# A change to a kernel

A Trainium2 kernel in raw Bass. Each change is traced through the code before it is run; then its result is given, and at the end why.

## The inputs

From the reference program:

~~~python
D_MODEL = 2048
BATCH = 1
SEQ = 256
DEPTH = 1
CHUNK = 64
HEAD_DIM = 64
A_Q_HEADS = D_MODEL // 2 // HEAD_DIM
A_KV_HEADS = A_Q_HEADS // 8
A_GROUP = A_Q_HEADS // A_KV_HEADS
A_WINDOW = 128
A_WINDOW_CHUNKS = A_WINDOW // CHUNK
B_HEADS = D_MODEL // 2 // HEAD_DIM
B_LEFT_CHUNKS = 8
B_REL_CLIP = 256
T5_BUCKETS = 32
T5_MAX_DIST = 128
D_FF = -(-8 * D_MODEL // (3 * 256)) * 256
A_QW = A_Q_HEADS * HEAD_DIM
A_KVW = A_KV_HEADS * HEAD_DIM
B_W = B_HEADS * HEAD_DIM
IN_COLS = A_QW + 2 * A_KVW + 3 * B_W + 2 * D_MODEL
EPS = 1e-6
NEG = -1e30
kernel_name = 'hybrid_swa_sink_chunk_relbias_block'
_drawn_inputs = setup_inputs
def setup_inputs(seed: int = 0) -> dict:
    key = jax.random.key(seed)
    ks = jax.random.split(key, 17)
    def nrm(k, shape, scale):
        return jax.random.normal(k, shape, jnp.float32) * scale
    return {
        'x': nrm(ks[0], (BATCH, SEQ, D_MODEL), 1.0),
        'norm_mix_g': 1.0 + nrm(ks[1], (DEPTH, D_MODEL), 0.02),
        'w_in': nrm(ks[2], (DEPTH, D_MODEL, IN_COLS), D_MODEL ** -0.5),
        'q_norm_a': 1.0 + nrm(ks[3], (DEPTH, HEAD_DIM), 0.02),
        'k_norm_a': 1.0 + nrm(ks[4], (DEPTH, HEAD_DIM), 0.02),
        'sink_a': nrm(ks[5], (DEPTH, A_Q_HEADS), 1.0),
        't5_bias': nrm(ks[6], (T5_BUCKETS, A_Q_HEADS), 0.3),
        'q_norm_b': 1.0 + nrm(ks[7], (DEPTH, HEAD_DIM), 0.02),
        'k_norm_b': 1.0 + nrm(ks[8], (DEPTH, HEAD_DIM), 0.02),
        'rel_bias_b': nrm(ks[9], (DEPTH, B_HEADS, 2 * B_REL_CLIP + 1), 0.3),
        'w_branch_a': nrm(ks[10], (DEPTH, A_QW, D_MODEL), A_QW ** -0.5),
        'w_branch_b': nrm(ks[11], (DEPTH, B_W, D_MODEL), B_W ** -0.5),
        'w_out': nrm(ks[12], (DEPTH, D_MODEL, D_MODEL), D_MODEL ** -0.5),
        'norm_ffn_g': 1.0 + nrm(ks[13], (DEPTH, D_MODEL), 0.02),
        'w_ffn_gate': nrm(ks[14], (DEPTH, D_MODEL, D_FF), D_MODEL ** -0.5),
        'w_ffn_up': nrm(ks[15], (DEPTH, D_MODEL, D_FF), D_MODEL ** -0.5),
        'w_ffn_down': nrm(ks[16], (DEPTH, D_FF, D_MODEL), D_FF ** -0.5),
    }
def setup_inputs(seed=0):
    import zlib
    import numpy as np
    out = dict(_drawn_inputs(seed))
    spreads = {}
    factors = {'norm_mix_g': 8.0,
     'q_norm_a': 8.0,
     'k_norm_a': 8.0,
     'sink_a': 8.0,
     'q_norm_b': 8.0,
     'k_norm_b': 8.0,
     'norm_ffn_g': 3.788}
    for name, (base, spread) in spreads.items():
        noise = np.random.default_rng([zlib.crc32(name.encode()), seed]).standard_normal(out[name].shape)
        drawn = base * np.exp(spread * noise) if base else spread * noise
        out[name] = __import__('jax').numpy.asarray(drawn.astype(out[name].dtype))
    for name, factor in factors.items():
        out[name] = (out[name] * factor).astype(out[name].dtype)
    return out
~~~

## The kernel

This version passes the check below. Parts that the changes do not touch are left out, as marked.

~~~python
from contextlib import ExitStack
import numpy as np
import concourse.bass as bass
from concourse import mybir
F32 = mybir.dt.float32
F32R = mybir.dt.float32r
ACT = mybir.ActivationFunctionType
ALU = mybir.AluOpType
AX = mybir.AxisListType
P = 128
COLS = 512
GROUP = COLS // P
HD = 64
PIECE_KT = 2
CHUNK_KT = 4
RAW_SLOTS = 4
SPLIT_SLOTS = 4
BIAS_SLOTS = 4
FF_BLOCKS = 4
DMA_RING = 2048
UNIT_KT = 4
UNIT = UNIT_KT * COLS
HI_SLOTS = 4
LO_SLOTS = 3
QUAD_SLOTS = 6
Q_STEPS = 48
B_STEPS = 24
B_QUADS = 5
EPS = 1e-6
NEG = -1e30
# ... lines 31 to 37 stand in the diff
    def __init__(self, kind, n, weight, row0, col0, cols, kts, lhs, kt0, pair):
        self.kind = kind
        self.n = n
        self.first = n == 0
        self.weight, self.row0, self.col0, self.cols = weight, row0, col0, cols
        self.kts, self.pieces = kts, kts // PIECE_KT
        self.lhs, self.kt0 = lhs, kt0
        self.pair = pair
        self.piece0 = 0
        self.chunk0 = 0
        self.set = None
        self.slot = 0
        self.done = 0
        self.prev = self.before = None
def plan(d, qa, kva, qb):
    kt = d // P
    kb = qa // P
    jobs = []
    turn = [0]
    def job(kind, n, weight, row0, col0, cols, kts, lhs, kt0, pair=None):
        if pair is None:
            pair = turn[0]
            turn[0] ^= 1
        jobs.append(Job(kind, n, weight, row0, col0, cols, kts, lhs, kt0, pair))
        return jobs[-1]
    b0 = qa + 2 * kva
    ga0 = b0 + 3 * qb
    job("qk", 0, "w_in", 0, 0, COLS, kt, "x", 0)
    job("kv", 0, "w_in", 0, qa, 2 * kva, kt, "x", 0)
    front = len(jobs)
    for n in range(2, d // COLS):
        job("ga", n, "w_in", 0, ga0 + n * COLS, COLS, kt, "x", 0, 0)
    for n in range(2):
        job("gb", n, "w_in", 0, ga0 + d + n * COLS, COLS, kt, "x", 0, 0)
    after = len(jobs)
# ... lines 73 to 95 left out
        j.before = last_of.get(j.pair)
# ... lines 97 to 110 left out
class Panel:
    def __init__(self, n, kind, col, kts, prev):
        self.n, self.kind, self.col, self.kts, self.prev = n, kind, col, kts, prev
# ... lines 114 to 119 left out
    def add_products(self):
# ... lines 121 to 123 left out
        rest = self.kts // UNIT_KT - 2
# ... lines 125 to 201 left out
def plan_panels(kt, ff_cols, d_cols, first_index, first_n):
    last_out = single("out", d_cols - 1, kt)
    panels = []
    def panel(kind, col, kts):
        panels.append(Panel(first_n + len(panels), kind, col, kts, panels[-1] if panels else None))
# ... lines 207 to 220 left out
    for p in panels:
        short = p.kind == "down" and p.col == 0 and p.kts < kt
# ... lines 223 to 261 left out
        p = load.panel
        return {"11": lambda: p.unit["M4"].index - 0.5, "12": lambda: p.unit["M7"].index,
                "22": lambda: p.index("M3", "M7"), "21": lambda: p.unit["M4"].index}.get(
                    load.name, lambda: p.unit[load.name].index)()
    for load in loads:
        slot = min(range(slots), key=lambda i: first_free[i] if held[i] is None else last_use(held[i]))
        load.slot = slot
        if held[slot] is not None:
            load.freed = ("sum", held[slot].panel) if held[slot].name == "11" else ("lo", last_use(held[slot]))
        held[slot] = load
        count[slot] += 1
        load.panel.slot[load.name] = slot
        load.panel.landed[load.name] = 16 * count[slot]
    freed = [("sum", load.panel) if load.name == "11" else ("lo", last_use(load)) for load in held]
    return loads, freed
def bucket_runs(buckets=32, max_dist=128):
    rel = np.arange(REL) - ORIGIN
    nb = buckets // 2
    exact = nb // 2
    n = np.abs(rel)
    large = exact + (np.log(np.maximum(n, 1) / exact) / np.log(max_dist / exact) * (nb - exact)).astype(np.int32)
    bucket = ((rel > 0) * nb + np.where(n < exact, n, np.minimum(large, nb - 1))).tolist()
    rising = [ORIGIN + 1, exact - 1, nb + 1, exact - 1]
    runs, i = [], 0
    while i < REL:
        if i == rising[0]:
            runs.append(tuple(rising))
            i += rising[1]
            continue
        count = next((c for c in range(1, REL - i) if bucket[i + c] != bucket[i]), REL - i)
        runs.append((i, count, bucket[i], 1))
# ... lines 293 to 299 stand in the diff
    NB = D // COLS
    QA, QB = w_branch_a.shape[1], w_branch_b.shape[1]
    KVA = (w_in.shape[2] - QA - 3 * QB - 2 * D) // 2
    HA = QA // HD
    KVH = KVA // HD
    PAIRS = QA // P
    NATT = 2 * PAIRS
    NH = COLS // HD
    NG = 2 * KT + 4
    HP = P // 2
    assert T == 2 and KVA == P and QA == QB and t5_heads.shape[0] == HA and S == 4 * HD
    jobs, after_branch = plan(D, QA, KVA, QB)
    PIECES = jobs[-1].piece0 + jobs[-1].pieces
    Q0 = jobs[2].piece0 - Q_STEPS
    HALVES = ((("qk", 1), ("qk", 2)), (("qk", 3), ("qk", 4)), (("qk", 5), ("v", 1)),
              (("ga", 0), ("ga", 1)))
    first_v, heads = plan_heads(KT, HALVES, Q0)
    q_units = [u for panel in heads for u in panel.order]
    q_loads, q_freed = plan_loads(q_units, [2 * RAW_SLOTS + 2 * slot + 2 for slot in range(RAW_SLOTS)] + [0, 1])
    last_q_slots = dict(zip(q_units[-10:], ((2, 2), (1, 0), (0, 1), (2, 2), (1, 0), (0, 1), (2, 2), (1, 0), (0, 1), (2, 2))))
    q_hi_free, q_lo_free = plan_splits(q_units, 0, Q0, 0, q_units[-8:], None, last_q_slots)
    B0 = after_branch.piece0 - B_STEPS
    gates, branches = plan_branch(KT, QA // P, B0, len(heads))
    b_units = [u for panel in branches for u in panel.order]
    b_loads, b_freed = plan_loads(b_units, [B0 - 2 * RAW_SLOTS + 2 * slot + 2 for slot in range(RAW_SLOTS)] + [B0 + 1])
    last_slots = dict(zip(b_units[-4:], ((3, 1), (2, 0), (0, 2), (3, 0))))
    b_hi_free, b_lo_free = plan_splits(b_units, B0, B0, B0 + 4, (), B0 + 4, last_slots)
    third_out, outs = plan_out(KT, len(heads) + len(branches), PIECES)
    last_out, panels = plan_panels(KT, w_ffn_gate.shape[2] // COLS, NB, PIECES + len(outs.order), outs.n + 1)
    units = outs.order + [u for panel in panels for u in panel.order]
    loads, _ = plan_loads(units, [PIECES - 2 * RAW_SLOTS + 2 * slot + 2 for slot in range(RAW_SLOTS)] + [0, 1])
# ... lines 331 to 335 left out
    assert PIECES % SPLIT_SLOTS == 0 and jobs[2].piece0 % SPLIT_SLOTS == 0 and B0 % SPLIT_SLOTS == 0
# ... lines 337 to 339 left out
    with ExitStack() as ctx:
        top = [nc.sbuf_base + (-nc.sbuf_base) % 64]
        def take(nbytes):
            offset = top[0]
            top[0] += nbytes + (-nbytes) % 32
            return offset
        def at(name, shape, dt, offset):
            return nc.alloc_sbuf_tensor_at(name, shape, dt, offset=offset)
        def sb(name, shape, dt=F32):
            return at(name, shape, dt, take(int(np.prod(shape[1:])) * 4))
        def sem(name):
            return ctx.enter_context(nc.semaphore(name))
        o_raw = take(RAW_SLOTS * CHUNK_KT * COLS * 4)
        raw = at("raw", [P, RAW_SLOTS, CHUNK_KT * COLS], F32, o_raw)
        o_oT_hi = take(KT * S * 4)
        oT_hi = at("oT_hi", [P, KT, S], F32R, o_oT_hi)
        o_w_hi = take(SPLIT_SLOTS * PIECE_KT * COLS * 4)
        w_hi = at("w_hi", [P, SPLIT_SLOTS, PIECE_KT * COLS], F32R, o_w_hi)
        o_oT_lo = take(KT * S * 4)
        oT_lo = at("oT_lo", [P, KT, S], F32R, o_oT_lo)
        o_w_lo = take(SPLIT_SLOTS * PIECE_KT * COLS * 4)
        w_lo = at("w_lo", [P, SPLIT_SLOTS, PIECE_KT * COLS], F32R, o_w_lo)
        quad = [at(f"quad{i}", [P, UNIT], F32, o_raw + i * UNIT * 4) for i in range(QUAD_SLOTS - 1)]
        quad.append(at(f"quad{QUAD_SLOTS - 1}", [P, UNIT], F32, o_oT_lo))
        u_hi = [at(f"u_hi{i}", [P, UNIT], F32R, o_w_hi + (i - 1) * UNIT * 4) for i in range(HI_SLOTS - 1)]
        u_lo = [at(f"u_lo{i}", [P, UNIT], F32R, o_w_lo + (i - 1) * UNIT * 4) for i in range(LO_SLOTS)]
        assert o_raw + (QUAD_SLOTS - 1) * UNIT * 4 <= o_w_hi - UNIT * 4 and o_oT_lo + UNIT * 4 <= o_w_lo - UNIT * 4
        o_xT_hi = take(KT * S * 4)
        o_xT_lo = take(KT * S * 4)
        xT_hi = at("xT_hi", [P, KT, S], F32R, o_xT_hi)
        xT_lo = at("xT_lo", [P, KT, S], F32R, o_xT_lo)
# ... lines 371 to 386 stand in the diff
        os_lo = at("os_lo", [P, 4, COLS], F32R, o_att + 4 * COLS * 4)
        o_sums = at("o_sums", [P, 4, COLS], F32, o_att + 4 * COLS * 4)
        o_blocks = at("o_blocks", [P, 4, COLS], F32, o_att)
        b_quad = quad[0:RAW_SLOTS] + [at(f"quad_b{RAW_SLOTS}", [P, UNIT], F32, o_att + 2 * UNIT * 4)]
        u_lo_b = at("u_lo_b", [P, UNIT], F32R, o_att + 3 * UNIT * 4)
        o_v = take(T * (QB + KVA) * 4)
        v_b = at("v_b", [P, T, QB], F32, o_v)
        v_a = at("v_a", [P, T, KVA], F32, o_v + T * QB * 4)
        t5_sb = at("t5_sb", [HA, t5_heads.shape[1]], F32, o_v)
        table_sb = at("table_sb", [HA, REL], F32, o_v + t5_heads.shape[1] * 4)
        o_bias = take(BIAS_SLOTS * 2 * 2 * P * 4)
        bias = at("bias", [P, BIAS_SLOTS, 2, 2 * P], F32, o_bias)
        bias_hi = at("bias_hi", [P, UNIT], F32R, o_bias)
        still = at("still", [P, P], F32, o_bias)
        u_hi_b = at("u_hi_b", [P, UNIT], F32R, o_v + UNIT * 4)
        h = at("h", [P, T, D], F32, o_v)
        fs_hi = at("fs_hi", [P, 4, COLS], F32R, o_v)
        fs_lo = at("fs_lo", [P, 4, COLS], F32R, o_v + 4 * COLS * 4)
        fs = at("fs", [P, 4, COLS], F32, o_v + 4 * COLS * 4)
        o_gate = take(T * D * 4)
        gate_a = [at(f"gate_a{n}", [P, T, COLS], F32, o_gate + place * T * COLS * 4) for n, place in enumerate((1, 0, 2, 3))]
        ms_lo = at("ms_lo", [P, 4, COLS], F32R, o_gate)
        ms = at("ms", [P, 4, COLS], F32, o_gate)
        xs_hi = at("xs_hi", [P, 4, COLS], F32R, o_gate)
        xs_lo = at("xs_lo", [P, 4, COLS], F32R, o_gate + 4 * COLS * 4)
        xs = at("xs", [P, 4, COLS], F32, o_gate + 4 * COLS * 4)
        part = at("part", [P, T, 2 * COLS], F32, o_gate)
        o_stage = take(4 * 2 * 3 * P * 4)
        prob = at("prob", [P, 2, 2, 3 * P], F32, o_stage)
        probT = at("probT", [P, 2, 2, 3 * P], F32, o_stage + 2 * 2 * 3 * P * 4)
        side_a = at("side_a", [P, T, COLS], F32, o_stage)
        side_b = at("side_b", [P, T, COLS], F32, o_stage + T * COLS * 4)
        staged = at("staged", [P, T, COLS], F32, o_stage + 2 * T * COLS * 4)
        evac = at("evac", [P, T, COLS], F32, o_stage)
        u_hi_stage = at("u_hi_stage", [P, UNIT], F32R, o_stage)
        b_m5 = at("b_m5", [P, GROUP, P], F32, o_stage + UNIT * 4)[:]
        u_hi.append(at(f"u_hi{HI_SLOTS - 1}", [P, UNIT], F32R, o_stage + T * COLS * 4))
        o_ms_hi = take(4 * COLS * 4)
        ms_hi = at("ms_hi", [P, 4, COLS], F32R, o_ms_hi)
# ... lines 426 to 434 stand in the diff
        x_rs = sb("x_rs", [P, T])
        h_ss = sb("h_ss", [P, T, NB])
        h_sum = sb("h_sum", [P, T])
        h_ms = sb("h_ms", [P, T])
        h_warm = sb("h_warm", [P, NB])
        h_rs = sb("h_rs", [P, T])
        q_ss = sb("q_ss", [P, T * NH])
        q_ms = sb("q_ms", [P, T * NH])
        q_rs = sb("q_rs", [P, T * NH])
        top_logit = sb("top_logit", [P, 2, 4])
        minus_top = sb("minus_top", [P, 2, 4])
        row_sum = sb("row_sum", [P, 2, 4])
        sink_gap = sb("sink_gap", [P, 2, 4])
        sink_exp = sb("sink_exp", [P, 2, 4])
        denom = sb("denom", [P, 2, 4])
        inv = sb("inv", [P, 2, 4])
        assert top[0] <= nc.sbuf_usable_end
        table = nc.dram_tensor("bias_table_a", [HA, REL], F32, kind="Internal").ap()
        bank = [ctx.enter_context(nc.psum_tensor(f"bank{i}", [P, COLS], F32)) for i in range(8)]
        S_BANK, T_BANK = 4, 6
        half_w_landed = [sem(f"half_w_landed{i}") for i in range(FINE_PIECES)]
        half_hi_ready = sem("half_hi_ready")
        half_x_hi_ready = sem("half_x_hi_ready")
        half_xT_ready = sem("half_xT_ready")
        first_landed = [sem(f"first_landed{i}") for i in range(KT // PIECE_KT)]
        landed = [sem(f"landed{i}") for i in range(RAW_SLOTS)]
        early_hi_ready = sem("early_hi_ready")
        early_lo_ready = sem("early_lo_ready")
        hi_ready = sem("hi_ready")
        lo_ready = sem("lo_ready")
# ... lines 465 to 471 stand in the diff
        h_landed = sem("h_landed")
        ident_ready = sem("ident_ready")
        masks_ready = sem("masks_ready")
        gq_ready = sem("gq_ready")
        table_made = sem("table_made")
        still_ready = sem("still_ready")
        pool_step = sem("pool_step")
        dve_step = sem("dve_step")
        x_ss_ready = sem("x_ss_ready")
        x_rs_ready = sem("x_rs_ready")
        h_ss_ready = sem("h_ss_ready")
        h_sum_ready = sem("h_sum_ready")
        h_rs_ready = sem("h_rs_ready")
        x_hi_ready = sem("x_hi_ready")
        scaled_ready = sem("scaled_ready")
        scaled_hi = sem("scaled_hi")
        xT_ready = sem("xT_ready")
        heads_ready = sem("heads_ready")
        q_ss_ready = sem("q_ss_ready")
        q_rs_ready = sem("q_rs_ready")
        heads_normed = sem("heads_normed")
        turned = sem("turned")
        qk_ready = sem("qk_ready")
        v_ready = sem("v_ready")
        scores_ready = sem("scores_ready")
        scores_read = sem("scores_read")
        top_ready = sem("top_ready")
        exp_ready = sem("exp_ready")
        prob_ready = sem("prob_ready")
        prob_turned = sem("prob_turned")
        probT_ready0 = sem("probT_ready0")
# ... lines 503 to 620 left out
        x_view = x[0].rearrange("(t p) d -> p t d", p=P)
        block = ctx.enter_context(nc.Block())
        @block.sync
        def _(sp):
            out_view = out[0].rearrange("(t p) d -> p t d", p=P)
            def quad_freed(freed):
                if freed[0] == "sum":
                    sp.wait_ge(sum_ready, sums(freed[1], "Z"))
                else:
                    sp.wait_ge(lo_ready, freed[1] + 1)
            def load_chunk(j, q):
                c = j.chunk0 + q
                slot = c % RAW_SLOTS
                if c < 2 * RAW_SLOTS:
                    sp.wait_ge(lo_ready, 2 * (c - RAW_SLOTS) + 2)
                elif c < 3 * RAW_SLOTS:
                    quad_freed(q_freed[slot])
                elif c < after_branch.chunk0:
                    sp.wait_ge(lo_ready, Q_STEPS + 2 * (c - RAW_SLOTS) + 2)
                elif c < after_branch.chunk0 + RAW_SLOTS:
                    quad_freed(b_freed[slot])
                else:
                    sp.wait_ge(lo_ready, Q_STEPS + B_STEPS + 2 * (c - RAW_SLOTS) + 2)
                w = weights[j.weight]
                rows = slice(j.row0 + q * CHUNK_KT * P, j.row0 + (q + 1) * CHUNK_KT * P)
                src = w[0, rows, bass.ds(j.col0, j.cols)].rearrange("(k p) n -> p k n", p=P)
                dst = raw[:, slot, 0:CHUNK_KT * j.cols].rearrange("p (k n) -> p k n", n=j.cols)
                sp.dma_start(dst, src).then_inc(landed[slot], 16)
            def load_first(j, k):
                width = PIECE_KT * P
                cs = slice(k * width, (k + 1) * width)
# ... lines 652 to 658 stand in the diff
                    sp.dma_start(dst[:, 1], src[:, 1]).then_inc(first_landed[k], 16)
                else:
                    sp.dma_start(dst, src).then_inc(first_landed[k], 16)
            def load_bias(i):
                b, n = i % 2, i // 2
                slot = i % BIAS_SLOTS
                if i >= BIAS_SLOTS:
                    sp.wait_ge(scores_read, i - BIAS_SLOTS + 1)
                if b:
                    src, pitch, origin = rel_bias_b, rel_bias_b.shape[2], (rel_bias_b.shape[2] - 1) // 2 - ORIGIN
                    parts = ((0, 0, 4 * HD), (HP, 0, 3 * HD))
                else:
                    src, pitch, origin = table, REL, 0
                    parts = ((0, 2 * HD, 2 * HD), (HP, HD, 2 * HD))
                for p0, key0, keys in parts:
                    rows = bass.AP(src.tensor, src.offset + 2 * n * pitch + origin + p0 + key0,
                                   [[1, HP], [pitch, 2], [1, keys]])
                    sp.dma_start(bias[p0:p0 + HP, slot, :, key0:key0 + keys], rows).then_inc(bias_landed[slot], 16)
            def load_quad(load):
                panel, name, slot, freed = load.panel, load.name, load.slot, load.freed
                if freed is None and panel.stage is q_stage:
                    if slot < RAW_SLOTS:
                        sp.wait_ge(lo_ready, 2 * RAW_SLOTS + 2 * slot + 2)
                elif freed is None and panel.stage is b_stage:
                    if slot < RAW_SLOTS:
                        sp.wait_ge(lo_ready, B0 - 2 * RAW_SLOTS + 2 * slot + 2)
                    else:
                        sp.wait_ge(piece_used, B0)
                elif freed is None:
                    if slot < RAW_SLOTS:
                        sp.wait_ge(lo_ready, PIECES - 2 * RAW_SLOTS + 2 * slot + 2)
                    else:
                        sp.wait_ge(piece_used, after_branch.piece0)
# ... lines 692 to 699 left out
                elif panel.kind == "gb":
                    w, row0, col0 = w_in, load.kt0 * P, QA + 2 * KVA + 3 * QB + D + panel.col * COLS
# ... lines 702 to 713 left out
                sp.dma_start(panel.stage.quad[slot][:].rearrange("p (k n) -> p k n", n=COLS), src).then_inc(panel.stage.landed[slot], 16)
# ... lines 715 to 720 left out
            def do_job(j):
# ... lines 722 to 733 left out
                for q in range(j.pieces // 2):
# ... lines 735 to 739 left out
                    if j is jobs[1] and q == 1:
                        for t in range(T):
                            sp.dma_start(x_rows[:, t, :], x_view[:, t, :]).then_inc(rows_landed, 16)
                    i = att_step(j, 2 * q, 4)
                    if i >= 0 and i // 2 < NATT:
                        if i == 0:
                            sp.wait_ge(table_stored, 16)
                            sp.wait_ge(masks_ready, 1)
                        load_bias(i // 2)
            run(sp, do_job)
            for c, load in enumerate(loads):
                if c > 1:
                    load_quad(load)
                if c == H_AFTER:
                    sp.wait_ge(merged, NB)
                    sp.dma_start(h[:], x_view).then_inc(h_landed, 16)
# ... lines 756 to 758 left out
            sp.wait_ge(piece_used, last_gu.index("M3", "M7") + 1)
            sp.wait_ge(out_added0, 16 * (last.down - last.col))
            sp.wait_ge(out_added1, 16 * (last.down - last.col))
            sp.dma_start(part[:], out_view[:, :, cs]).then_inc(part_landed, 16)
            sp.wait_ge(tail_ready, 2)
            sp.dma_start(out_view[:, :, cs][:, :, 0:COLS], part[:, :, 0:COLS]).then_inc(out_stored, 16)
            sp.wait_ge(tail_ready, 3)
            sp.dma_start(out_view[:, 0, cs][:, COLS:], part[:, 0, COLS:]).then_inc(out_stored, 16)
            for q in range(2):
                right = slice(COLS + q * COLS // 2, COLS + (q + 1) * COLS // 2)
                sp.wait_ge(tail_ready, 4 + q)
                sp.dma_start(out_view[:, 1, cs][:, right], part[:, 1, right]).then_inc(out_stored, 16)
            sp.wait_ge(out_added0, 16 * last.down)
            sp.wait_ge(out_added1, 16 * last.down)
            sp.wait_ge(out_stored, 64)
        @block.gpsimd
        def _(pool):
# ... lines 776 to 786 left out
            for first, count, bucket, buckets in runs:
                src = t5_sb[:, bucket:bucket + buckets]
                nc.gpsimd.tensor_copy(table_sb[:, first:first + count],
                                      src if buckets == count else src.to_broadcast([HA, count])).then_inc(table_made, 1)
# ... lines 791 to 796 left out
            rsqrt(x_rs[:], x_ms[:], x_ss[:], D, T, x_rs_ready)
# ... lines 798 to 832 left out
            for panel in panels:
                sum_q(panel)
                if panel.i == 0:
                    store_h(NB - 1)
                    pool.wait_ge(h_sum_ready, 1)
                    rsqrt(h_rs[:], h_ms[:], h_sum[:], D, T, h_rs_ready)
# ... lines 839 to 843 left out
        def _(act):
            A = nc.scalar.activation
            def split_hi(j, k):
# ... lines 847 to 858 left out
                w = PIECE_KT * j.cols
# ... lines 860 to 865 left out
            def fine_piece_hi(j, k):
                kt = k * PIECE_KT
                dst = w_hi[:, k, 0:2 * COLS]
                src = raw[:, k // 2, k % 2 * PIECE_KT * COLS:(k % 2 + 1) * PIECE_KT * COLS]
                act.wait_ge(x_landed[k], 16)
                A(xT_hi[:, kt, :], x_turned[:, kt, :], ACT.Copy, scale=g_col[:, kt:kt + 1]).then_inc(half_x_hi_ready, 1)
                act.wait_ge(half_w_landed[k], 16)
                A(dst[:, 0:COLS], src[:, 0:COLS], ACT.Copy).then_inc(half_hi_ready, 1)
                A(xT_hi[:, kt + 1, :], x_turned[:, kt + 1, :], ACT.Copy, scale=g_col[:, kt + 1:kt + 2]).then_inc(x_hi_ready, 1)
                act.wait_ge(first_landed[k], 16)
                A(dst[:, COLS:], src[:, COLS:], ACT.Copy).then_inc(hi_ready, 1)
            def gained_to_hi(i):
                act.wait_ge(x_landed[i], 16)
                for c in range(2):
                    kt = 2 * i + c
                    ins = A(xT_hi[:, kt, :], x_turned[:, kt, :], ACT.Copy, scale=g_col[:, kt:kt + 1])
# ... lines 882 to 894 left out
            def turned_to_heads(n, kind, col):
# ... lines 896 to 898 left out
                for t in range(T):
                    if kind == "kv":
                        dst, kvs = kT_a[:, :, tokens(t)], KVH
                        scale = g_col[:, 2 * KT + 1:2 * KT + 2]
                    else:
# ... lines 904 to 908 left out
                        else:
                            scale = g_col[:, 2 * KT + 3:2 * KT + 4]
                    A(dst, bank[T_BANK + t][:, 0:kvs * P].rearrange("p (k s) -> p k s", k=kvs), ACT.Copy,
                      scale=scale).then_inc(qk_ready, 1)
            def head_out(n, t, src):
                if n:
                    act.wait_ge(heads_normed, n)
                cols = src.shape[1]
# ... lines 917 to 945 left out
                    copy_probT(i + 1)
            def gate_out(j):
                gate, ready = (gate_a, ga_ready) if j.kind == "ga" else (gate_b, gb_ready)
                act.wait_ge(piece_used, j.piece0 + j.pieces)
                out_of_psum(j, lambda t: gate[j.n][:, t, :], slice(0, COLS)).then_inc(ready, 1)
            def follow(j, k, pieces):
                if j.kind in ("ga", "gb") and k == (1 if (j.kind, j.n) == ("ga", 1) else 3):
                    gate_out(j)
                if j.kind == "ba" and k < 2:
                    open_early_gb(k)
                if j.kind == "bb" and k == (5 if pieces > 4 else 3):
                    turned_to_hi(j, mT_hi, j.n)
                if j.kind == "bb" and j.n == 2 and k == 0:
                    act.wait_ge(ms_summed, 1)
                    A(ms_hi[:], ms[:], ACT.Copy).then_inc(ms_hi_ready, 1)
            def exp_scores(i):
                s = i % 2
                act.wait_ge(top_ready, i + 1)
                for e in range(2):
                    for t in range(T):
                        v = scores_of(prob[:, s], e, t)
                        q = 2 * e + t
                        A(v, v, ACT.Exp, bias=minus_top[:, s, q:q + 1],
                          accum_out=row_sum[:, s, q:q + 1]).then_inc(exp_ready, 1)
                A(sink_exp[:, s, :], sink_gap[:, s, :], ACT.Exp).then_inc(exp_ready, 1)
            def copy_probT(i):
                act.wait_ge(prob_turned, i + 1)
                A(probT[:, i % 2, 0, :], bank[T_BANK][:, 0:3 * P], ACT.Copy).then_inc(probT_ready0, 1)
            def split_o(i):
                act.wait_ge(o_summed, i + 1)
                A(oT_hi[:, (i % 2) * PAIRS + i // 2, :], out_bank(i)[:, 0:S], ACT.Copy).then_inc(o_hi, 1)
# ... lines 977 to 987 stand in the diff
                if j is after_branch:
                    do_branch()
                for k in range(j.pieces):
                    if j.prev is None and k < FINE_PIECES:
                        fine_piece_hi(j, k)
                        continue
                    if j.prev is None:
                        gained_to_hi(k)
                    split_hi(j, k)
                    if j.prev is jobs[0] and k in (3, 5):
                        t = (3, 5).index(k)
                        act.wait_ge(rows_landed, 16 * T)
                        A(x_rows[:, t, :], x_rows[:, t, :], ACT.Square,
                          accum_out=x_ss[:, t:t + 1]).then_inc(x_ss_ready, 1)
                    if j in jobs[-3:-1] and k == 3:
                        early_unit_hi(jobs[-3:-1].index(j))
                    a = att_step(j, k, SPLIT_SLOTS)
                    if a % 4 == 3 and 0 <= a < B0 - ATT_PIECE0:
                        attend(a)
                    if j.prev is not None:
                        follow(j.prev, k, j.pieces)
                    if a % 4 == 3 and 0 <= a < B0 - ATT_PIECE0:
                        exp_scores(2 * (a // 4) + 2)
                    if a % 4 != 3 and 0 <= a < B0 - ATT_PIECE0:
                        attend(a)
            def unit_hi(u):
                panel, st, slot = u.panel, u.panel.stage, u.panel.slot[u.raw]
                if u.name in ("M5", "M6", "M4"):
                    act.wait_ge(sum_ready, sums(panel, {"M5": "P", "M6": "R", "M4": "Z"}[u.name]))
                elif u.name == "M7":
                    act.wait_ge(q_summed, 16 * (panel.n + 1))
# ... lines 1019 to 1022 left out
                if st is f_stage and u.hi == HI_SLOTS - 1:
                    act.wait_ge(xT_ready, KT // PIECE_KT + NB)
# ... lines 1025 to 1281 left out
        def _(dve):
# ... lines 1283 to 1290 left out
            def split_lo(j, k):
                p = j.piece0 + k
                dve.wait_ge(hi_ready, p + 1)
                w = PIECE_KT * j.cols
# ... lines 1295 to 1298 left out
            def fine_piece_lo(k):
                kt = k * PIECE_KT
                dve.wait_ge(half_x_hi_ready, k + 1)
                V.scalar_tensor_tensor(xT_lo[:, kt, :], x_turned[:, kt, :], g_col[:, kt:kt + 1], xT_hi[:, kt, :].bitcast(F32),
                                       ALU.mult, ALU.subtract).then_inc(half_xT_ready, 1)
                dve.wait_ge(x_hi_ready, k + 1)
                V.scalar_tensor_tensor(xT_lo[:, kt + 1, :], x_turned[:, kt + 1, :], g_col[:, kt + 1:kt + 2],
                                       xT_hi[:, kt + 1, :].bitcast(F32), ALU.mult, ALU.subtract).then_inc(xT_ready, 1)
            def gained_to_lo(i):
                dve.wait_ge(x_hi_ready, i + 1)
                for c in range(2):
                    kt = 2 * i + c
                    ins = V.scalar_tensor_tensor(xT_lo[:, kt, :], x_turned[:, kt, :],
                                                 g_col[:, kt:kt + 1], xT_hi[:, kt, :].bitcast(F32),
                                                 ALU.mult, ALU.subtract)
                ins.then_inc(xT_ready, 1)
            def scale_h(n, sets):
                dve.wait_ge(turned, sets)
                if n:
                    dve.wait_ge(xT_ready, KT // PIECE_KT + n)
                g0 = KT + n * GROUP
                for t in range(T):
                    ins = V.tensor_tensor(by_group(staged[:, t, :]), by_group(bank[T_BANK + t][:]),
                                          g_col[:, g0:g0 + GROUP, None].to_broadcast([P, GROUP, P]), ALU.mult)
# ... lines 1323 to 1406 left out
            def softmax_top(i):
# ... lines 1408 to 1414 left out
                for e in range(2):
                    for t in range(T):
                        q = 2 * e + t
                        tile = bias[:, i % BIAS_SLOTS, e, :] if t else bias[:, i % BIAS_SLOTS, e, P:2 * P]
                        start = NEG if b else sink[:, 2 * n + e:2 * n + e + 1]
# ... lines 1420 to 1427 left out
                else:
                    V.tensor_tensor(sink_gap[:, s, :].rearrange("p (e t) -> p e t", t=T),
                                    sink[:, 2 * n:2 * n + 2, None].to_broadcast([P, 2, T]),
# ... lines 1431 to 1439 left out
                        v = scores_of(prob[:, s], e, t)
                        V.tensor_scalar(v, v, inv[:, s, 2 * e + t:2 * e + t + 1], None, ALU.mult)\
                            .then_inc(prob_ready, 1)
            def copy_probT(i):
                dve.wait_ge(prob_turned, i + 1)
                V.tensor_copy(probT[:, i % 2, 1, :], bank[T_BANK + 1][:, 0:3 * P]).then_inc(probT_ready1, 1)
            def split_o(i):
                dve.wait_ge(o_hi, i + 1)
                at_kt = (i % 2) * PAIRS + i // 2
                V.tensor_tensor(oT_lo[:, at_kt, :], out_bank(i)[:, 0:S], oT_hi[:, at_kt, :].bitcast(F32),
                                ALU.subtract).then_inc(o_ready, 1)
            def attend(a):
                i = 2 * (a // 4)
                if a % 4 == 0:
                    if i < NATT:
                        softmax_top(i)
                        softmax_top(i + 1)
                    else:
                        split_o(i - 1)
                if a % 4 == 1:
                    if i:
                        split_o(i - 2)
                        split_o(i - 1)
                    softmax_scale(i)
                    if i == 0:
                        softmax_scale(1)
                if a % 4 == 2:
                    copy_probT(i)
                    if i:
                        softmax_scale(i + 1)
                if a % 4 == 3:
# ... lines 1471 to 1477 stand in the diff
                if j is after_branch:
                    do_branch()
                for k in range(j.pieces):
                    if j.prev is None and k < FINE_PIECES:
                        fine_piece_lo(k)
                    elif j.prev is None:
                        gained_to_lo(k)
                    split_lo(j, k)
                    if j is jobs[1]:
                        if k == 1:
                            x_block(0, 0, 0)
                        if k == 2:
                            x_block(1, 0, 1)
                        if k == 3:
                            x_block(3, 1, 1)
                        if k == 4:
                            x_block(2, 1, 0)
                            x_form(2)
                        if k == 5:
                            x_form(0)
                        if k == 6:
                            x_form(1)
                        if k == 7:
                            x_form(3)
                    if j.prev is None and k == 6:
                        for b in range(2):
                            V.tensor_scalar(gq[:, b:b + 1], g_col[:, 2 * KT + 2 * b:2 * KT + 2 * b + 1],
                                            float(HD) ** -0.5, None, ALU.mult).then_inc(gq_ready, 1)
                    if j in jobs[-3:-1] and k == 3:
                        early_unit_lo(jobs[-3:-1].index(j))
                    if j.prev is not None:
# ... lines 1509 to 1556 left out
            def x_block(form, group, t):
                V.tensor_tensor(by_group(blocks[:, form, :]), xT_hi[:, groups(group), tokens(t)].bitcast(F32),
                                xT_lo[:, groups(group), tokens(t)].bitcast(F32), ALU.add).then_inc(dve_step, 1)
                steps[0] += 1
            def x_form(form):
                dve.wait_ge(dve_step, steps[0])
                if form == 2:
                    ins = V.tensor_tensor(xs[:, 2, :], blocks[:, 0, :], blocks[:, 1, :], ALU.subtract)
                if form == 0:
                    ins = V.tensor_tensor(xs[:, 0, :], blocks[:, 1, :], blocks[:, 3, :], ALU.subtract)
                if form == 1:
                    ins = V.scalar_tensor_tensor(xs[:, 1, :], xs[:, 2, :], -1.0, blocks[:, 3, :], ALU.mult, ALU.subtract)
                if form == 3:
                    ins = V.tensor_tensor(xs[:, 3, :], xs[:, 1, :], blocks[:, 2, :], ALU.add)
# ... lines 1571 to 1634 left out
            def o_block(form, group, t, k0=0, k1=GROUP):
                kts = slice(group * GROUP + k0, group * GROUP + k1)
                V.tensor_tensor(by_group(o_blocks[:, form, :])[:, k0:k1], oT_hi[:, kts, tokens(t)].bitcast(F32),
                                oT_lo[:, kts, tokens(t)].bitcast(F32), ALU.add).then_inc(dve_step, 1)
# ... lines 1639 to 1720 left out
            def hidden_lo(panel):
                top = [bank[T_BANK + t][:] for t in range(T)]
                first = panel.block_slot == 0
                dve.wait_ge(rows_hi, T * NB + hidden_turned(panel) + (1 if first else T))
                if first:
# ... lines 1726 to 1733 left out
                for t in range(1 if first else T):
# ... lines 1735 to 1775 left out
            def first_unit(u):
# ... lines 1777 to 1799 left out
                if u.name == "M2":
                    dve.wait_ge(piece_used, last_out.unit[f"O{KT // UNIT_KT - 1}"].index + 1)
# ... lines 1802 to 1862 left out
        def _(pe):
# ... lines 1864 to 1882 left out
            def scores(i):
                b, n = i % 2, i // 2
                if i == 0:
                    pe.wait_ge(qk_ready, T * (3 * PAIRS // GROUP + 1))
# ... lines 1887 to 1891 left out
                for t in (1, 0):
                    for e in range(2):
                        rows = slice(e * HD, (e + 1) * HD)
                        keys = slice(0, (t + 1) * P)
                        k = qT[rows, 2 * PAIRS + n, keys] if b else kT_a[rows, 2 * n // (HA // KVH), keys]
                        dst = scores_bank(i, e)[:, 0:2 * P] if t else scores_bank(i, e)[:, 2 * P:3 * P]
                        ins = M(dst, qT[rows, b * PAIRS + n, tokens(t)], k, start=True, stop=True)
# ... lines 1899 to 1911 left out
            def values(i):
# ... lines 1913 to 1918 left out
                for e in range(2):
                    rows = slice(e * HD, (e + 1) * HD)
                    v, col = (v_b, (2 * n + e) * HD) if b else (v_a, 2 * n // (HA // KVH) * HD)
# ... lines 1922 to 1927 left out
            def operand_ready(j, kt):
                g = kt // GROUP
                if j.kind == "bb" and j.first and g == 0:
                    pe.wait_ge(o_ready, NATT)
            def multiply(j, k):
# ... lines 1933 to 1939 left out
                for q in range(PIECE_KT):
                    kt = k * PIECE_KT + q
# ... lines 1942 to 1955 left out
                for q in range(PIECE_KT):
                    kt = k * PIECE_KT + q
                    w = slice(q * j.cols, (q + 1) * j.cols)
                    for t in range(T):
                        sums = bank[2 * j.pair + t][:, 0:j.cols]
                        ins = M(sums, hi[:, j.kt0 + kt, tokens(t)], w_lo[:, p % SPLIT_SLOTS, w], start=False,
                                stop=kt == j.kts - 1)
                ins.then_inc(piece_used, 1)
            pe.wait_ge(still_ready, 1)
            spin(SPINS)
# ... lines 1966 to 2012 left out
            def rows_of(tiles, kt0, t):
                hi, lo = tiles
# ... lines 2015 to 2132 left out
            def left_ready(panel, group):
                if panel.kind == "gu":
                    pe.wait_ge(xT_ready, KT // PIECE_KT + group + 1)
# ... lines 2136 to 2159 left out
            def out_unit(u):
                pe.wait_ge(hi_ready, u.index + 1)
                first = 4 if u.panel is last_out else 2
# ... lines 2163 to 2167 left out
                for t in range(T):
                    ins = product(u, bank[first + t], *rows_of((mT_hi, mT_lo), u.kt0, t), u.kt0 == 0)
# ... lines 2170 to 2260 left out
                        half = COLS // 2
                        product(u, bank[T_BANK], *own(panel, u.kt0, 1), True, 0, half).then_inc(e_left_summed, 1)
                        pe.wait_ge(e_left_added, 1)
                        ins = product(u, bottom(panel), *own(panel, u.kt0, 1), False, half, half)
                    else:
                        ins = product(u, bottom(panel), *own(panel, u.kt0, 1), False)
                ins.then_inc(piece_used, 1)
            for u in outs.order:
                (out_unit if u.name[0] == "U" else outs_unit)(u)
                if u.name == "M2":
                    turn_set(last_bb)
                if u.name == "N3":
                    turn_h(0)
                if u.name == "U2":
                    turn_h(1)
            for u in panels[0].order:
                if u.name[0] == "O":
                    out_unit(u)
                else:
                    unit(u)
                if u.name == "M1":
                    turn_h(NB - 2)
                if u.name == "M2":
                    turn_h(NB - 1)
            for panel in panels[1:]:
                for u in panel.order:
                    unit(u)
                    if u.name == "M2" and panel.prev.kind == "gu":
                        turn_hidden(panel.prev)
_INS = ["x", "w_in", "rel_bias_b", "w_branch_a", "w_branch_b", "w_out",
        "w_ffn_gate", "w_ffn_up", "w_ffn_down"]
# ... lines 2292 to 2302 stand in the diff
    import concourse.bacc as bacc
# ... lines 2304 to 2310 stand in the diff
        args.append(nc.dram_tensor(f"in_{name}", a.shape, mybir.dt.from_np(a.dtype), kind="ExternalInput").ap())
    out = nc.dram_tensor("out", inputs["x"].shape, F32, kind="ExternalOutput").ap()
    build(nc, *args, out)
    r = run_bass_kernel_spmd(nc, [arrays], core_ids=[0])
    return r.results[0]["out"]
~~~

## The check

Each version is built for the chip and then run in the instruction-level simulator with its race detector on. The run must end, and the outputs must be finite and agree with the reference within bounds. A version can fail by a data race, a semaphore race, a deadlock, NaN or inf, wrong values, a read of memory that it has not written, or a refusal by the build. The simulator fills memory that was never written with NaN and refuses most reads of bytes that still belong to an earlier tile.

## Change 1, to the kernel above

~~~diff
--- before.py
+++ after.py
@@ -31,7 +31,7 @@
 REL = 384
 ACT_TAILS = ((28, 29, 30), (31,), (32,))
 DVE_TAILS = ((29, 30), (31,), (32,))
-SPINS = 10
+SPINS = 8
 FINE_PIECES = 3
 ORIGIN = 255
 class Job:
@@ -293,7 +293,7 @@
         i += count
     return runs
 def build(nc, x, w_in, rel_bias_b, w_branch_a, w_branch_b, w_out, w_ffn_gate, w_ffn_up, w_ffn_down,
-          xT, gains, t5_heads, out):
+          xT, head, t5_heads, out):
     _, S, D = x.shape
     T = S // P
     KT = D // P
@@ -371,16 +371,23 @@
         x21 = at("x21", [P, KT, S], F32, o_xT_hi)[:, 0:GROUP, P:2 * P]
         m5 = at("m5", [P, KT, S], F32, o_xT_hi)[:, 0:GROUP, P:2 * P]
         f21 = at("f21", [P, KT, S], F32, o_xT_lo)[:, 0:GROUP, P:2 * P]
+        ng = NG + HA + -(NG + HA) % 8
+        o_gains = take(ng * 4)
         o_att = take(2 * KT * S * 4)
+        assert o_att == o_gains + ng * 4
+        gains_x = at("gains_x", [P, ng + KT * S], F32, o_gains)
+        g_col = gains_x[:, 0:ng]
+        sink = g_col[:, NG:NG + HA]
         qT = at("qT", [P, 3 * PAIRS, S], F32, o_att)
         kT_a = at("kT_a", [P, KVH, S], F32, o_att + 3 * PAIRS * S * 4)
         mT_hi = at("mT_hi", [P, KT, S], F32R, o_att)
         mT_lo = at("mT_lo", [P, KT, S], F32R, o_att + KT * S * 4)
-        x_rows = at("x_rows", [P, T, D], F32, o_att)
+        x_rows = at("x_rows", [P, T, D], F32, o_att + KT * S * 4)
         fT_hi = at("fT_hi", [P, KT, S], F32R, o_att)
         fT_lo = at("fT_lo", [P, KT, S], F32R, o_att + KT * S * 4)
-        blocks = at("blocks", [P, 4, COLS], F32, o_att + 2 * PAIRS * S * 4)
-        x_turned = at("x_turned", [P, KT, S], F32, o_att + KT * S * 4)
+        blocks = at("blocks", [P, 4, COLS], F32, o_att)
+        x_turned = gains_x[:, ng:].rearrange("p (k s) -> p k s", k=KT)
+        first_x = gains_x[:, 0:ng + PIECE_KT * S]
         q_m5 = at("q_m5", [P, GROUP, P], F32, o_att + (3 * PAIRS + KVH) * S * 4)[:]
         assert (3 * PAIRS + KVH) * S + GROUP * P <= 2 * KT * S
         os_hi = at("os_hi", [P, 4, COLS], F32R, o_att)
@@ -426,9 +433,7 @@
         gate_b = [at(f"gate_b{n}", [P, T, COLS], F32, (o_ms_hi if n < 2 else o_v) + n % 2 * T * COLS * 4) for n in range(NB)]
         m21 = sb("m21", [P, GROUP, P])
         ident = sb("ident", [P, P])
-        g_col = sb("g_col", [P, NG + HA])
         gq = sb("gq", [P, 2])
-        sink = g_col[:, NG:NG + HA]
         minus_half = sb("minus_half", [P, T * NH])
         x_ss = sb("x_ss", [P, T])
         x_ms = sb("x_ms", [P, T])
@@ -465,7 +470,6 @@
         piece_used = sem("piece_used")
         x_landed = [sem(f"x_landed{i}") for i in range(KT // PIECE_KT)]
         rows_landed = sem("rows_landed")
-        g_landed = sem("g_landed")
         t5_landed = sem("t5_landed")
         table_stored = sem("table_stored")
         bias_landed = [sem(f"bias_landed{i}") for i in range(BIAS_SLOTS)]
@@ -652,7 +656,10 @@
                 kts = slice(k * PIECE_KT, (k + 1) * PIECE_KT)
                 src = weights[j.weight][0, cs, bass.ds(j.col0, j.cols)].rearrange("(k p) n -> p k n", p=P)
                 dst = raw[:, k // 2, k % 2 * PIECE_KT * COLS:(k % 2 + 1) * PIECE_KT * COLS].rearrange("p (k n) -> p k n", n=COLS)
-                sp.dma_start(x_turned[:, kts, :], xT[k]).then_inc(x_landed[k], 16)
+                if k == 0:
+                    sp.dma_start(first_x, head).then_inc(x_landed[0], 16)
+                else:
+                    sp.dma_start(x_turned[:, kts, :], xT[k - 1]).then_inc(x_landed[k], 16)
                 if k < FINE_PIECES:
                     if k:
                         sp.dma_start(dst[:, 0], src[:, 0]).then_inc(half_w_landed[k], 16)
@@ -977,11 +984,9 @@
             last_gate = jobs[jobs.index(after_branch) - 1]
             first = jobs[0]
             act.dma_start(raw[:, 0, 0:COLS], weights[first.weight][0, 0:P, bass.ds(first.col0, COLS)]).then_inc(half_w_landed[0], 16)
-            act.dma_start(g_col[:], gains).then_inc(g_landed, 16)
             act.dma_start(t5_sb[:], t5_heads).then_inc(t5_landed, 16)
             act.wait_ge(ident_ready, 1)
             A(sink_gap[:, 0, :], ident[:, 0:4], ACT.Copy)
-            act.wait_ge(g_landed, 16)
             def do_job(j):
                 if j is jobs[2]:
                     do_heads()
@@ -1471,7 +1476,7 @@
                     if i + 2 == NATT:
                         split_o(i)
                     copy_probT(i + 1)
-            dve.wait_ge(g_landed, 16)
+            dve.wait_ge(x_landed[0], 16)
             def do_job(j):
                 if j is jobs[2]:
                     do_heads()
@@ -2292,11 +2297,13 @@
 def by_k_tile(x):
     s, d = x.shape
     return np.ascontiguousarray(x.T.reshape(d // (PIECE_KT * P), PIECE_KT, P, s).transpose(0, 2, 1, 3))
-def gain_columns(inputs):
+def gains_and_first(inputs, first):
     tiles = [inputs[name][0].reshape(-1, P).T for name in ("norm_mix_g", "norm_ffn_g")]
     pairs = [np.tile(inputs[name][0], 2)[:, None] for name in ("q_norm_a", "k_norm_a", "q_norm_b", "k_norm_b")]
     sink = [np.broadcast_to(inputs["sink_a"][0], (P, inputs["sink_a"].shape[-1]))]
-    return np.ascontiguousarray(np.concatenate(tiles + pairs + sink, axis=1))
+    gains = np.concatenate(tiles + pairs + sink, axis=1)
+    gains = np.pad(gains, ((0, 0), (0, -gains.shape[1] % 8)))
+    return np.ascontiguousarray(np.concatenate([gains, first.reshape(P, -1)], axis=1))
 def t5_by_head(inputs):
     return np.ascontiguousarray(inputs["t5_bias"].T)
 def kernel(**inputs):
@@ -2304,7 +2311,8 @@
     from concourse.bass_utils import run_bass_kernel_spmd
     nc = bacc.Bacc("TRN2", target_bir_lowering=False, num_devices=1, dynamic_dma_scratch_size=DMA_RING)
     arrays, args = {}, []
-    laid_out = {"xT": by_k_tile(inputs["x"][0]), "gains": gain_columns(inputs), "t5_heads": t5_by_head(inputs)}
+    xT = by_k_tile(inputs["x"][0])
+    laid_out = {"xT": np.ascontiguousarray(xT[1:]), "head": gains_and_first(inputs, xT[0]), "t5_heads": t5_by_head(inputs)}
     for name in _INS + list(laid_out):
         a = laid_out[name] if name in laid_out else np.ascontiguousarray(inputs[name])
         arrays[f"in_{name}"] = a
~~~

### Trace

1. Hunks in order.
- SPINS goes from 10 to 8 (PE warm-up).
- The `build` argument `gains` becomes `head`.
- In the layout, `gains_x` is taken just before `o_att`; `g_col`, `sink`, `x_turned` and `first_x` become views of it; `x_rows` moves to the second half of the `o_att` region and `blocks` to the first.
- The old `sb("g_col")` and old `sink` go.
- Semaphore `g_landed` goes.
- `load_first` loads `first_x` from `head` for k = 0 and `xT[k - 1]` otherwise.
- ACT loses the gains DMA and its wait.
- DVE waits on `x_landed[0]` instead of `g_landed`.
- The host builds `head` and drops tile 0 from `xT`.

2. Sizes. KT = 16, T = 2, HA = 16, NG = 36, so NG + HA = 52. In `NG + HA + -(NG + HA) % 8` the unary minus binds before `%`: (-52) % 8 = 4, so ng = 56 and 224 bytes. `take` pads to 32 and 224 is 7 × 32, so `o_att == o_gains + ng * 4` holds. The old `g_col` took 208 bytes padded to 224. The total is the same to the byte, so the `top[0]` assert is unaffected.

3. Shapes of the joint load. `by_k_tile` gives [8, 128, 2, 256]. `xT[0]` reshaped to (128, -1) is [128, 512]. Gains are 16 + 16 + 4 + 16 = 52 columns, padded by (-52) % 8 = 4 to 56. `head` is therefore [128, 568]. `first_x` is columns 0 to 56 + 2·256 = 568. Column 56 lands on byte `o_att`, which is `x_turned[:, 0, 0]`. The two k-tiles follow in (k, s) order, as `rearrange("p (k s) -> p k s", k=KT)` over 4096 columns expects. The padding is on both sides of the copy, so nothing slides.

4. Remaining tiles. k = 1 reads `xT[0]` of the shortened array, which is old tile 1, into kts 2:4; k = 7 reads `xT[6]`, old tile 7, into kts 14:16. The host array has 7 entries, so the index stays in bounds. Argument order is `_INS`, then `xT`, `head`, `t5_heads`, then `out`, matching the new signature.

5. Are gains read before they land? On ACT, the first statement of `fine_piece_hi(j, 0)` is `act.wait_ge(x_landed[k], 16)`, and only then comes `scale=g_col[:, kt:kt + 1]`. Before it ACT's only compute is `A(sink_gap[:, 0, :], ident[:, 0:4], ACT.Copy)`, which does not touch gains. All later ACT uses follow that wait on the same queue. On DVE, `dve.wait_ge(x_landed[0], 16)` stands before `do_job`, ahead of `gq`, `sink` and the `xT_lo` products. `x_landed[0]` gets exactly one increment of 16, from one DMA. The Trainium skill's DMA page says the full 16 means all the data landed, so both gains and x tiles are covered. Two engines waiting on one semaphore that only rises adds no ambiguity.

6. Operand legality. `g_col` and `x_turned` are now access patterns rather than tensors. `g_col[:, g0:g0 + GROUP, None]` uses None on a pattern; `sink[:, 2 * n:2 * n + 2, None]` did this on a slice before. The DVE and ACT operands remain [P, 1] float32 columns at 4-byte addresses and [P, S] rows. The `first_x` copy has 128 partitions and 2272 contiguous bytes each, inside `gains_x` of 4152 columns. These close.

7. Overlaps in the `o_att` region (32768 bytes). `x_turned` now holds 0..16383; `x_rows` ([P, 2, 2048]) holds 16384..32767; `blocks` (8192 bytes) holds 0..8191. Before, `x_turned` was at 16384 with `blocks` at 2·8·256·4 = 16384 and `x_rows` at 0. The two halves are exchanged, with `blocks` still over k-tiles 0 to 7 of `x_turned`. Of the other residents, `qT` (0..24575), `kT_a` (24576..26623) and `q_m5` (26624..28671) do not move, so their pairings change and need a trace.

8. `blocks` over `x_turned`. The first `x_block` runs on DVE in `jobs[1]`, k = 1. By then DVE has run `gained_to_lo(7)`, which waited `x_hi_ready` at 8; ACT raises this after its last `x_turned` read. DVE's own reads of those k-tiles are covered by the wait of `split_lo` on `hi_ready` at 10, which ACT raises behind `piece_used` at 6, which PE raises behind `xT_ready` at 6. No reader remains.

9. The `x_rows` DMA, issued in `jobs[1]` at q = 1 without its own wait. Its new bytes 16384..32767 must have no earlier user. The early residents are `x_turned` and `blocks`, both in the low half now, so the transfer meets nothing. ACT reads it after `act.wait_ge(rows_landed, 16 * T)`, both transfers counted.

10. `kT_a` and `qT[16:24]` now lie over `x_rows`. They are written by ACT's `turned_to_heads`; the Square instructions run on ACT at k = 3 and 5 of `jobs[1]`. The printed ACT loop and `follow` call no `turned_to_heads` for "qk" or "kv" during `jobs[1]`, so those writes come later, after both transfers were waited for, and behind ACT's wait on `x_rs_ready`, which Pool raises behind `x_ss_ready` and which so covers the Squares.

11. `q_m5` now lies over `x_rows[:, 1]`. Its writer is in left-out lines. By its name it holds the M5 product of the head panels, which `if j is jobs[2]: do_heads()` starts; PE needs ACT's splits of those units, issued after Square k = 5. That points to an ordered write, although the writer itself is not printed.

12. `qT[0:4]` (0..4095) now lies over `blocks` forms 0 and 1, the tightest new pair. DVE last reads form 0 in `x_form(2)` at k = 4 and form 1 in `x_form(0)` at k = 5; `blocks[3]` is read at k = 6 and `blocks[2]` at k = 7. Could ACT write `qT` sooner? ACT reaches the heads only in `do_heads`, after `split_hi(jobs[1], 7)`. The slot reuse alone shows only that an earlier DVE piece finished. The write also needs the chain `head_out` on ACT, the normalisation counted by `heads_normed`, the PE transposition counted by `turned`, then `turned_to_heads`. `head_out` is itself uncalled in the printed `jobs[1]` path. If DVE normalises in its own `do_heads`, it does so after `x_form(3)`, and the chain orders the write. The DVE call site is in left-out lines; nothing printed contradicts this, and the later tiles `qT[4:8]` come from a head panel that needs the finished `xs` forms.

13. SPINS. `spin(SPINS)` follows `pe.wait_ge(still_ready, 1)` and precedes the real products; no printed wait counts its trips. Two fewer warm-up trips change time alone.

14. Removed DMA. ACT's queue keeps the `half_w_landed[0]` and `t5_landed` transfers. Both printed `g_landed` waits are gone with the semaphore, and no wait on it remains in the printed code.

15. Weighing. Shapes, landing counts and the exchanged halves agree. The riskiest access is the `qT[0:4]` write over `blocks`; it rests on ACT reaching heads only at `if j is jobs[2]: do_heads()` and on the `heads_normed` chain, part of which is unprinted. No failure is met on the printed lines, so the forecast is a pass, with a data race as the remaining risk.

Verdict before the run: it passes the check (chance of passing: 83 in 100).

### Result

The version passed the check. It also gave the right result on a Trainium2 chip.

## Why change 1 passed

A near version read memory that it had not written, or went out of bounds:

~~~text
RuntimeError: Attempt to read data for sbuf tensor x_turned_80 (id: 37) accessed memory that's potentially conflicting with
  - first_x_81 (line 347, 
~~~

From that version to this one:

~~~diff
--- before.py
+++ after.py
@@ -376,5 +376,6 @@
         o_att = take(2 * KT * S * 4)
         assert o_att == o_gains + ng * 4
-        g_col = at("g_col", [P, ng], F32, o_gains)
+        gains_x = at("gains_x", [P, ng + KT * S], F32, o_gains)
+        g_col = gains_x[:, 0:ng]
         sink = g_col[:, NG:NG + HA]
         qT = at("qT", [P, 3 * PAIRS, S], F32, o_att)
@@ -385,7 +386,7 @@
         fT_hi = at("fT_hi", [P, KT, S], F32R, o_att)
         fT_lo = at("fT_lo", [P, KT, S], F32R, o_att + KT * S * 4)
-        blocks = at("blocks", [P, 4, COLS], F32, o_att + 2 * PAIRS * S * 4)
-        x_turned = at("x_turned", [P, KT, S], F32, o_att)
-        first_x = at("first_x", [P, ng + PIECE_KT * S], F32, o_gains)
+        blocks = at("blocks", [P, 4, COLS], F32, o_att)
+        x_turned = gains_x[:, ng:].rearrange("p (k s) -> p k s", k=KT)
+        first_x = gains_x[:, 0:ng + PIECE_KT * S]
         q_m5 = at("q_m5", [P, GROUP, P], F32, o_att + (3 * PAIRS + KVH) * S * 4)[:]
         assert (3 * PAIRS + KVH) * S + GROUP * P <= 2 * KT * S
@@ -657,5 +658,5 @@
                 dst = raw[:, k // 2, k % 2 * PIECE_KT * COLS:(k % 2 + 1) * PIECE_KT * COLS].rearrange("p (k n) -> p k n", n=COLS)
                 if k == 0:
-                    sp.dma_start(first_x[:], head).then_inc(x_landed[0], 16)
+                    sp.dma_start(first_x, head).then_inc(x_landed[0], 16)
                 else:
                     sp.dma_start(x_turned[:, kts, :], xT[k - 1]).then_inc(x_landed[k], 16)
~~~

The weak point is one transfer that must fill two things read under other names. `sp.dma_start(first_x, head)` lands 56 columns of gains (52 and 4 of padding) and two k-tiles, 568 columns. ACT and DVE then read them as `g_col` and `x_turned`.

The lines that keep this right make all three views of one allocation: `g_col = gains_x[:, 0:ng]`, `x_turned = gains_x[:, ng:].rearrange(...)` and `first_x = gains_x[:, 0:ng + PIECE_KT * S]`. The landing is ordered by `x_landed[0]`, which both engines wait on at 16, its full count.

The near version placed the three with separate `at(...)` calls at overlapping addresses. Its `first_x` covered its `g_col` and the first 2048 bytes per partition of its `x_turned`. The message names exactly that pair: a read of `x_turned_80` conflicting with `first_x_81`. Likely the read is the first tile in `fine_piece_hi`. The deciding rule comes from the check's statement and the message: the simulator refuses most reads of bytes still belonging to another tensor.

The near version also kept `blocks` at byte 16384 of `o_att`. If `x_rows` stood there as now, which the diff between the two leaves unchanged, the two would overlap while Square still needed the rows. No run shows that. Here `blocks` lies in the first half, over an already consumed `x_turned`.

The trace in hindsight. The forecast was right. Step 3 decided it on the data side, with 568 columns in matching order, and step 5 on the ordering side. The deciding point, one tensor behind all three names, appears only in passing, in step 1 as "become views of it" and in step 6 as "inside `gains_x` of 4152 columns". The trace never asked whether a read under another name is accepted, and ranked `qT[0:4]` over `blocks` as riskiest.



Steps 10 to 12 rested on left-out call sites; step 11 also inferred the writer of `q_m5` from its name. The pass shows no race reported at those places, in the simulator, and a right result on the chip.

To carry over. When one transfer is made to fill buffers that later code reads under other names, check that the written and read names are views of one allocation, not separate allocations at overlapping addresses, and recheck what shares the moved bytes.
